# A change to a kernel

A Trainium2 kernel in raw Bass. Each change is traced through the code before it is run; then its result is given, and at the end why.

## The inputs

From the reference program:

~~~python
D_MODEL = 1024
BATCH = 1
SEQ = 2048
DEPTH = 2
CTX_LEN = 256
GRID_W = 64
EPS = 1e-6
N_DIR = 2
W_BRANCH = D_MODEL // 4
D_MIX = 4 * W_BRANCH
ML_HEADS = 4
ML_DH = W_BRANCH // ML_HEADS
ML_CHUNK = 128
DA_HEADS = 4
DA_V = W_BRANCH // DA_HEADS
DA_QK = DA_V // 2
Q_BLOCK = 128
ROPE_BASE = 10000.0
ROPE_AXIS = DA_QK // 2
SSM_HEADS = 4
SSM_P = W_BRANCH // SSM_HEADS
SSM_D_INNER = SSM_HEADS * SSM_P
SSM_GROUPS = 2
SSM_N = 128
SSM_CONV = 3
SSM_CHUNK = 128
SSM_XBC = SSM_D_INNER + 2 * SSM_GROUPS * SSM_N
HG_HEADS = 4
HG_DK = W_BRANCH // HG_HEADS
HG_DV = W_BRANCH // HG_HEADS
HG_CHUNK = 16
D_IN = sum(n for _, n in SEGMENTS)
kernel_name = "hybrid_mlstm_diffattn_ssd_hgrn2_prefix_dit"
F32 = jnp.float32
~~~

The reference program's inputs, by name, type and shape:

~~~text
x: float32 [1, 2048, 1024]
c: float32 [1, 1024]
ctx: float32 [1, 256, 1024]
c_ctx: float32 [1024]
w_mod: float32 [2, 1024, 3072]
b_mod: float32 [2, 3072]
norm_g: float32 [2, 1024]
w_in: float32 [2, 1024, 4632]
w_out: float32 [2, 1024, 1024]
ml_gate_b: float32 [2, 2, 2, 4]
ml_norm_g: float32 [2, 256]
da_lambda: float32 [2, 4, 32]
da_norm_g: float32 [2, 64]
ss_conv_w: float32 [2, 3, 768]
ss_conv_b: float32 [2, 768]
ss_dt_bias: float32 [2, 2, 4]
ss_a_log: float32 [2, 2, 4]
ss_d: float32 [2, 4]
ss_norm_g: float32 [2, 256]
hg_lower: float32 [2, 2, 256]
hg_norm_g: float32 [2, 256]
final_g: float32 [1024]
~~~

## The kernel

This version passes the check below. Parts that the changes do not touch are left out, as marked.

~~~python
from contextlib import ExitStack
import itertools
import math
import numpy as np
import concourse.bass as bass
from concourse import mybir
F32 = mybir.dt.float32
BF16 = mybir.dt.bfloat16
ALU = mybir.AluOpType
ACT = mybir.ActivationFunctionType
AX = mybir.AxisListType
P = 128
D = 1024
SEQ = 2048
CTX = 256
DEPTH = 2
KT = D // P
CT = CTX // P
NT = (SEQ + CTX) // P
# ... lines 20 to 29 left out
OFF = {}
_o = 0
for _n, _w in _SEG:
    OFF[_n] = _o
# ... lines 34 to 37 left out
BLOCKS = [(0, 512), (512, 512), (1024, 272), (1296, 512), (1808, 512), (2320, 512), (2832, 264),
# ... lines 39 to 44 left out
def dram_constants():
# ... lines 46 to 83 left out
    rope = np.zeros((SEQ + CTX, 48), np.float32)
# ... lines 85 to 99 left out
    def then(self, ins):
        self.mark(ins)
        self.wait()
# ... lines 103 to 116 left out
class Kernel:
    def __init__(self, nc, ins, out, preset=()):
# ... lines 119 to 122 left out
        self.st, self.y, self.stream, self.modrow, self.rows = a["st"], a["y"], a["stream"], a["modrow"], a["rows"]
        self.kb = nc.dram_tensor("kb", (NT, 96, P), BF16, kind="ExternalInput" if "kb" in preset else "Internal").ap()
        self.rope = ins["c_rope"].rearrange("(t p) n -> t p n", p=P)
    def sb(self, c, name, shape, dt=F32):
        return c.enter_context(self.nc.sbuf_tensor(f"{self.tag}_{name}", shape, dt))
    def sem(self, c, name):
        return c.enter_context(self.nc.semaphore(f"{self.tag}_{name}"))
    def sems(self, c, names):
        return {n: self.sem(c, n) for n in names.split()}
    def clear(self, sems):
        for s in sems:
            self.nc.gpsimd.sem_clear(s)
        self.nc.all_engine_barrier()
def modulation(k):
# ... lines 137 to 140 left out
    with ExitStack() as c:
# ... lines 142 to 153 left out
        ps = k.bank
        s = k.sems(c, "w_in0 w_in1 small_in sum_mm copied col_mm mod_out row_mm row_out act_step dve_step stored "
                      "sigma_e sc_ready lb_e lb_l")
        with nc.Block() as block:
            @block.sync
            def _(sp):
# ... lines 160 to 175 left out
                for l in range(DEPTH):
                    sp.dma_start(bg[:, l], k.x["b_mod"][l, 2 * D:3 * D].unsqueeze(0).to_broadcast([2, D])).then_inc(s["small_in"], 16)
# ... lines 178 to 194 left out
            def _(act):
# ... lines 196 to 198 left out
                A(t0[:], cc[:], ACT.Exp, scale=-1.0).then_inc(s["sigma_e"], 1)
                act.wait_ge(s["lb_e"], 1)
                A(hd[:, :, :, 2], hd[:, :, :, 1], ACT.Exp).then_inc(s["act_step"], 1)
                act.wait_ge(s["act_step"], 1)
                A(hd[:, :, :, 3], hd[:, :, :, 2], ACT.Ln, bias=1.0).then_inc(s["lb_e"], 1)
                for n in range(NB):
# ... lines 205 to 207 left out
                    A(part[n % 2][:], ps[n % 2][:], ACT.Copy).then_inc(s["copied"], 1)
            @block.vector
            def _(dve):
# ... lines 211 to 228 left out
                for n in range(NB):
                    l, m = n // 6, 4 * (n % 6)
                    dve.wait_ge(s["col_mm"], n + 1)
                    V.tensor_tensor(k.mod[:, l, m:m + 4, :], ps[2 + n % 2][:, 0:8].rearrange("p (m a) -> p m a", a=2),
                                    bm[:, l, m:m + 4].unsqueeze(2).to_broadcast([P, 4, 2]), ALU.add).then_inc(s["mod_out"], 1)
                    if n % 6 >= GATE:
                        o = slice((n % 6 - GATE) * 512, (n % 6 - GATE + 1) * 512)
                        dve.wait_ge(s["row_mm"], 2 * l + n % 6 - GATE + 1)
                        V.tensor_tensor(grow[:, l, o], ps[4 + n % 2][0:2, :], bg[:, l, o], ALU.add).then_inc(s["row_out"], 1)
            @block.tensor
            def _(pe):
# ... lines 240 to 242 left out
                def sums(n):
                    pe.wait_ge(s[f"w_in{n % IN}"], 16 * (n // IN + 1))
                    if n >= 2:
                        pe.wait_ge(s["copied"], n - 1)
                    for q in range(KT):
                        j = q % 4
                        ins = T(ps[n % 2][32 * j:32 * j + 32], sc[:, q], w[n % IN][:, q], start=(q < 4), stop=(q >= 4),
                                skip_group_check=True)
                    ins.then_inc(s["sum_mm"], 1)
                def collect(n):
                    pe.wait_ge(s["copied"], n + 1)
                    if n >= 2:
                        pe.wait_ge(s["mod_out"], n - 1)
                    if n % 6 >= GATE:
                        if n >= 6:
                            pe.wait_ge(s["row_out"], n % 6 - GATE + 1)
                        T(ps[4 + n % 2][0:2, :], pair[:], part[n % 2][:], start=True, stop=True).then_inc(s["row_mm"], 1)
                    for m in range(4):
                        ins = T(ps[2 + n % 2][:, 2 * m:2 * m + 2], part[n % 2][:, m * P:(m + 1) * P], pair[:], start=True, stop=True)
# ... lines 262 to 268 left out
def hold(sp, sem, value, turns):
    sp.wait_ge(sem, value)
    sp.sem_inc(turns, 1)
def layer_input(k, l):
    if l == 0:
        return (k.x["ctx"][0].rearrange("(t p) n -> t p n", p=P), k.x["x"][0].rearrange("(t p) n -> t p n", p=P))
    return k.stream[0:CT], k.stream[CT:NT]
def projection(k, l):
# ... lines 277 to 283 stand in the diff
    order = sorted(gated)
    with ExitStack() as c:
        early = len(k.W)
# ... lines 287 to 289 left out
        u = k.sb(c, "ut", [P, DIN])
        e = [k.sb(c, f"e{b}", [P, 512]) for b in range(2)]
        h = [k.sb(c, f"h{b}", [P, 512]) for b in range(3)]
# ... lines 293 to 298 stand in the diff
        ps = k.bank
        junk = ps[7]
# ... lines 301 to 307 stand in the diff
            for kind, first, n in ((1, 0, 1), (0, 1, (NT - CT) // 2)):
                with eng.Fori(0, n) as i:
                    yield i + first, kind, i * 2
        with nc.Block() as block:
            @block.gpsimd
            def _(gp):
# ... lines 314 to 316 left out
                for r, kind, i in rounds(gp):
                    for b in range(2):
                        gp.wait_ge(s["x_free"], r * 2 + (b + 1))
                        gp.dma_start(xt[b][:], (xc_ if kind else xl)[i + b]).then_inc(s[f"x_in{b}"], 16)
            @block.sync
            def _(sp):
                for n in [f"st{n}" for n in range(10)] + ["st_row0", "st_row1", "st_dt", "st_kk"]:
                    sp.sem_inc(s[n], 16)
                sp.dma_start(ng[:], k.x["norm_g"][l].rearrange("(k p) -> p k", p=P)).then_inc(s["small_in"], 16)
                if l:
                    sp.dma_start(lbr[:].rearrange("p a n -> p (a n)"),
                                 k.rows[l].rearrange("a n -> (a n)").unsqueeze(0).to_broadcast([P, 1024])) \
                        .then_inc(s["small_in"], 16)
                for q in range(early, KT):
# ... lines 331 to 340 stand in the diff
                                hold(sp, s["lf_done"], r * 2 + (b + 1), s["turns"])
                                hold(sp, s["kk_ready"], r * 2 + (b + 1), s["turns"])
                                sp.dma_start(k.u[t, :, OFF["hg_k"]:UW], kk[:]).then_inc(s["st_kk"], 16)
                            if n == 5:
                                continue
                            if n == 6:
                                v = u[:, OFF["ss_xbc"]:OFF["ss_xbc"] + XBC]
                                sp.dma_start(k.xbc[t + 1, 1:P + 1], v).then_inc(s["st6"], 16)
                                sp.dma_start(k.xbc[t, P + 1:P + 2], v[0:1]).then_inc(s["st_row0"], 16)
                                sp.dma_start(k.xbc[t + 2, 0:1], v[P - 1:P]).then_inc(s["st_row1"], 16)
                                sp.dma_start(k.u[t, :, OFF["ss_dt"]:OFF["ss_dt"] + 8],
                                             u[:, OFF["ss_dt"]:OFF["ss_dt"] + 8]).then_inc(s["st_dt"], 16)
                                continue
# ... lines 354 to 359 stand in the diff
                if l:
                    pe.wait_ge(k.w_early, 16 * early)
                for b in range(RING):
                    pe.sem_inc(s[f"bank_free{b}"], 1)
                def turn(r, b):
# ... lines 365 to 367 left out
                    for q in range(KT):
                        ins = nc.tensor.transpose(ps[5 + q // 4][:, (q % 4) * P:(q % 4 + 1) * P],
                                                  xt[b][:, q * P:(q + 1) * P], k.ident[:])
                    ins.then_inc(s["xT_mm"], 1)
                def products(r, b, n):
                    c0, w = BLOCKS[n]
                    pe.wait_ge(s[f"bank_free{n % RING}"], r * 4 + (2 * b + n // RING + 1))
                    for q in range(KT):
                        ins = nc.tensor.matmul(ps[n % RING][:, 0:w], hT[b][:, q], W[q][:, c0:c0 + w],
                                               start=(q == 0), stop=(q == KT - 1))
                    ins.then_inc(s["block_mm"], 1)
# ... lines 379 to 390 left out
            def _(act):
# ... lines 392 to 395 left out
                for r, kind, i in rounds(act):
                    for b in range(2):
                        act.wait_ge(s[f"x_in{b}"], r * 16 + 16 * (1 + k.loaded_before))
# ... lines 399 to 405 left out
                        st.then(nc.scalar.activation(sm[:, 3:4], sm[:, 2:3], ACT.Ln, scale=1.0 / D, bias=epsc[:]))
                        st.then(nc.scalar.activation(sm[:, 4:5], sm[:, 3:4], ACT.Exp, scale=-0.5))
                        nc.scalar.activation(xt[b][:], xt[b][:], ACT.Copy, scale=sm[:, 4:5]).then_inc(s["xn_ready"], 1)
# ... lines 409 to 414 stand in the diff
                            if n in (5, 6):
                                act.wait_ge(s["st_row0"], t * 16 + 16)
                                act.wait_ge(s["st_row1"], t * 16 + 16)
                            if n == 6:
                                act.wait_ge(s["st_dt"], t * 16 + 16)
                            for a, wd, f in plain[n]:
                                ins = nc.scalar.activation(u[:, a:a + wd], bank[:, a - c0:a - c0 + wd], ACT.Copy, scale=f)
                            if plain[n]:
                                ins.then_inc(s["copied"], 1)
                            if n in gated:
                                a, wd, _k = gated[n]
                                g = order.index(n)
                                act.wait_ge(s["e_free"], r * 10 + (b * 5 + g + 1))
                                nc.scalar.activation(e[g % 2 if b == 0 else (g + 1) % 2][:, 0:wd],
# ... lines 429 to 438 stand in the diff
                                nc.scalar.activation(h[1][:], h[0][:], ACT.Ln, bias=1.0).then_inc(s["lf_log"], 1)
                                act.wait_ge(s["lf_key"], r * 2 + (b + 1))
                                act.wait_ge(s["st_kk"], t * 16 + 16)
                                nc.scalar.activation(kk[:], h[2][:], ACT.Exp).then_inc(s["kk_ready"], 1)
                                if l:
                                    act.wait_ge(s["lf_neg2"], r * 2 + (b + 1))
                                    st.then(nc.scalar.activation(h[0][:], h[0][:], ACT.Exp))
# ... lines 446 to 448 left out
            def _(dve):
                st = Steps(dve, s["dve_step"])
                dve.wait_ge(s["small_in"], 16 * (1 + bool(l)))
# ... lines 452 to 455 left out
                def modulate(r, b, kind):
                    dve.wait_ge(s["xT_mm"], r * 2 + (b + 1))
                    dve.sem_inc(s["x_free"], 1)
                    for q in range(KT):
                        ins = nc.vector.tensor_scalar(hT[b][:, q], ps[5 + q // 4][:, (q % 4) * P:(q % 4 + 1) * P],
# ... lines 461 to 463 left out
                for r, kind, i in rounds(dve):
                    modulate(r, 0, kind)
                    for b in range(2):
                        for n in range(10):
# ... lines 468 to 473 stand in the diff
                                dve.wait_ge(s["exp_done"], r * 10 + (b * 5 + g + 1))
                                eb = e[g % 2 if b == 0 else (g + 1) % 2][:, 0:wd]
                                st.then(nc.vector.tensor_scalar(eb, eb, 1.0, None, ALU.add))
                                if how == "sigmoid":
                                    ins = nc.vector.reciprocal(u[:, a:a + wd], eb)
                                else:
                                    st.then(nc.vector.reciprocal(eb, eb))
                                    ins = nc.vector.tensor_tensor(u[:, a:a + wd], bank_of(ps, n)[:, a - c0:a - c0 + wd],
                                                                  eb, ALU.mult)
                                ins.then_inc(s["gated_done"], 1)
                                dve.wait_ge(s["gated_done"], r * 10 + (b * 5 + g + 1))
                                dve.sem_inc(s["e_free"], 1)
# ... lines 486 to 492 stand in the diff
                                st.then(nc.vector.scalar_tensor_tensor(h[1][:], z, 0.0, h[1][:], ALU.min, ALU.subtract))
                                if l:
                                    st.then(nc.vector.tensor_tensor(h[1][:], h[1][:], lbr[:, 0], ALU.add))
# ... lines 496 to 509 left out
def bank_of(ps, n):
    return ps[n % 5]
class Banks:
    def __init__(self, k, c, jobs):
        self.k = k
        self.place, self.per = {}, {}
        for bank, names in jobs.items():
            for i, n in enumerate(names.split()):
                self.place[n] = (bank, i)
            self.per[bank] = len(names.split())
        self.full = {b: k.sem(c, f"bank{b}_full") for b in jobs}
        self.free = {b: k.sem(c, f"bank{b}_free") for b in jobs}
    def __getitem__(self, job):
        return self.k.bank[self.place[job][0]]
# ... lines 524 to 536 left out
    def sems(self):
        return list(self.full.values()) + list(self.free.values())
def gates(k, l):
    nc = k.nc
    with ExitStack() as c:
# ... lines 542 to 567 left out
        ps = k.bank
        s = k.sems(c, "loaded raw_done e_done gate_done row_mm row_copied m_done mt_mm mt_copied end_mm end_copied "
# ... lines 570 to 573 left out
        with nc.Block() as block:
# ... lines 575 to 594 left out
            def _(dve):
# ... lines 596 to 624 left out
                V.tensor_copy(idb[:], k.ident[:]).then_inc(s["m_done"], 1)
# ... lines 626 to 661 left out
            def _(act):
# ... lines 663 to 679 left out
                A(mt[:].rearrange("p t n -> p (t n)"), ps[4][:, 0:NT * 8], ACT.Copy).then_inc(s["mt_copied"], 1)
# ... lines 681 to 697 left out
                A(arg[:, 3], arg[:, 2], ACT.Exp).then_inc(s["a_ready"], 1)
# ... lines 699 to 766 left out
        bk, A = self.bk, self.k.nc.scalar.activation
# ... lines 768 to 770 left out
        ins = A(self.gh[:], b[:, 256:258], ACT.Exp)
# ... lines 772 to 775 left out
        V = self.k.nc.vector
# ... lines 777 to 799 left out
        V, bk, d = self.k.nc.vector, self.bk, self.d
# ... lines 801 to 820 left out
def states(k, l):
    nc = k.nc
    NLOAD = 9
    with ExitStack() as c:
# ... lines 825 to 839 left out
        s = k.sems(c, "consts_in memsets zero_rows in0 in1 tile_done dve_step conv_gp conv_sum conv_exp conv_done "
# ... lines 841 to 844 left out
        with nc.Block() as block:
            @block.sync
            def _(sp):
                sp.sem_inc(s["tile_done"], 2 * ENG)
                sp.dma_start(cw[:].rearrange("p a n -> p (a n)"),
                             k.x["ss_conv_w"][l].rearrange("a n -> (a n)").unsqueeze(0).to_broadcast([P, 3 * XBC])) \
                    .then_inc(s["consts_in"], 16)
                sp.dma_start(cb[:], k.x["ss_conv_b"][l].unsqueeze(0).to_broadcast([P, XBC])).then_inc(s["consts_in"], 16)
                sp.dma_start(tri[:], k.x["c_tri"]).then_inc(s["consts_in"], 16)
# ... lines 854 to 870 left out
            def _(gp):
# ... lines 872 to 877 left out
                gp.wait_ge(s["consts_in"], 48)
# ... lines 879 to 887 left out
            def _(dve):
                V = nc.vector
                st = Steps(dve, s["dve_step"])
                dve.wait_ge(s["consts_in"], 48)
# ... lines 892 to 913 left out
            def _(act):
# ... lines 915 to 920 left out
                for n, t, b in tile_rounds(act, True):
# ... lines 922 to 924 left out
                    A(xe[:], x3[b][:, 0], ACT.Exp, scale=-1.0).then_inc(s["conv_exp"], 1)
# ... lines 926 to 933 left out
            def _(pe):
                bk.credit(pe)
                pe.wait_ge(s["consts_in"], 48)
# ... lines 937 to 945 left out
        k.clear(list(s.values()) + bk.sems())
def per_buffer(n, b, loads):
    return (n - b) * (8 * loads) + 16 * loads
class Turns:
    def __init__(self, k, c, uses):
        self.k, self.bank, self.nth = k, {}, {}
# ... lines 952 to 955 left out
        self.full = {b: k.sem(c, f"bank{b}_full") for b in self.count}
        self.free = {b: k.sem(c, f"bank{b}_free") for b in self.count}
    def __getitem__(self, job):
        return self.k.bank[self.bank[job]]
    def take(self, pe, job):
        if self.nth[job] > 1:
            pe.wait_ge(self.free[self.bank[job]], self.nth[job] - 1)
    def done(self, ins, job):
        ins.then_inc(self.full[self.bank[job]], 1)
    def wait(self, eng, job):
        eng.wait_ge(self.full[self.bank[job]], self.nth[job])
    def release(self, ins, job):
        ins.then_inc(self.free[self.bank[job]], 1)
    def freed(self, eng, job):
        eng.wait_ge(self.free[self.bank[job]], self.nth[job])
    def sems(self):
        return list(self.full.values()) + list(self.free.values())
def skew(a, offset, dims):
    return bass.AP(a.tensor, a.offset + offset, [list(a.ap[0])] + dims)
def mixing(k, l):
# ... lines 976 to 1004 left out
    with ExitStack() as c:
        two = lambda name, shape, dt=F32: [k.sb(c, f"{name}{b}", shape, dt) for b in range(2)]
# ... lines 1007 to 1058 left out
        s = k.sems(c, "consts_in memsets small_ready sel_in in0 in1 in2 hgin0 hgin1 hgin2 pe_done dve_done pool_done "
# ... lines 1060 to 1074 left out
        with nc.Block() as block:
            @block.sync
            def _(sp):
                for o, i in consts:
                    sp.dma_start(o, i).then_inc(s["consts_in"], 16)
# ... lines 1080 to 1085 left out
                for t in TILES:
# ... lines 1087 to 1091 left out
                    sp.dma_start(hg[b][:], u[:, OFF["ss_z"]:UW]).then_inc(s[f"hgin{b}"], 16)
# ... lines 1093 to 1107 left out
            def _(gp):
# ... lines 1109 to 1119 left out
                gp.wait_ge(s["consts_in"], 16 * len(consts))
# ... lines 1121 to 1177 left out
            def _(act):
# ... lines 1179 to 1184 left out
                def drain(job, out, func=ACT.Copy, w=512):
# ... lines 1186 to 1196 left out
                def exps(t, v):
                    n = LEVELS * t + v
                    if v == 0:
# ... lines 1200 to 1202 left out
                        drain(("E", t, 0), f3(Ec[t % 2][:]), ACT.Exp)
# ... lines 1204 to 1207 left out
                    drain(("E", t, v), f3(E[v % 2][:]), ACT.Exp)
                def statistics(t):
# ... lines 1210 to 1223 left out
                    A(rstd[:], rstd[:], ACT.Exp, scale=-0.5).then_inc(s["rstd_ready"], 1)
# ... lines 1225 to 1232 left out
                for t in TILES:
                    for v in range(STEPS):
# ... lines 1235 to 1247 left out
                        if v == 1:
# ... lines 1249 to 1252 left out
                            drain(("sum", t), eh[:], ACT.Exp, w=256)
                            drain(("mlarg0", t), f2(Pm[0][:]), ACT.Exp)
                        if v == 2:
                            drain(("mlarg1", t), f2(Pm[1][:]), ACT.Exp)
                            if t:
                                act.wait_ge(s["Ls_ready"], t)
                            drain(("ssarg0", t), f2(L[0][:]), ACT.Exp)
                        if v == 3:
                            drain(("ssarg1", t), f2(L[1][:]), ACT.Exp)
# ... lines 1262 to 1268 left out
            def _(dve):
                V = nc.vector
                st = Steps(dve, s["dve_step"])
                dve.wait_ge(s["consts_in"], 16 * len(consts))
# ... lines 1273 to 1275 left out
                V.tensor_copy(negb[:], neg[:].unsqueeze(2).to_broadcast([P, 2, H, P])).then_inc(s["small_ready"], 1)
# ... lines 1277 to 1419 left out
            def _(pe):
                T = nc.tensor.matmul
                pe.wait_ge(s["consts_in"], 16 * len(consts))
# ... lines 1423 to 1575 left out
        k.clear(list(s.values()) + bk.sems())
DQ = 32
RG = 4
QG = 4
PTB = 4
PRO = (0, 2, 6)
def attention(k, l):
# ... lines 1583 to 1587 left out
    groups = lat + [(0, CT, list(range(CT)), [(0, CTX)])] * (l == 0)
# ... lines 1589 to 1591 left out
    for x, (g, a) in enumerate(halves):
        first.append(len(steps))
        steps += [(x, i) for i in range(len(groups[g][2]))]
# ... lines 1595 to 1597 left out
    def maxima_of(x):
        nq, chunks = groups[halves[x][0]][1], groups[halves[x][0]][3]
        wide = [(q, 1, a) for q in range(nq) for a, (lo, hi) in enumerate(chunks) if hi - lo > 256]
        narrow = [(q, 2, a) for q in range(0, nq, 2) for a, (lo, hi) in enumerate(chunks) if hi - lo <= 256]
        return [("mx", x, *j, 1 - pr) for j in wide + narrow for pr in range(2)]
# ... lines 1603 to 1618 left out
    for i in SLOTS:
# ... lines 1620 to 1626 left out
            if p == 0 and i in turn:
                uses.append((("turn", turn[i]), next(pair)))
        for job in extras[i]:
            u = next(pair)
# ... lines 1631 to 1646 stand in the diff
        mneg = k.sb(c, "mneg", [P, QG, RG])
        mr = k.sb(c, "mr", [P, QG, RG])
        MM = k.sb(c, "MM", [P, QG, P], BF16)
        MT = two("MT", [P, QG * P], BF16)
        AS = two("AS", [P, 2, QG * P])
        rd = k.sb(c, "rd", [P, QG, RG])
        om = two("om", [P, QG, DH])
        lmp = k.sb(c, "lmp", [P, 2])
        o = two("o", [P, QG, 256])
        sq = k.sb(c, "sq", [P, QG, 256])
        z = two("z", [P, QG, 256])
        ssq = k.sb(c, "ssq", [P, QG * H])
        gr = k.sb(c, "gr", [P, DH])
        lv = k.sb(c, "lv", [P, 4, DQ])
        lm = k.sb(c, "lm", [P, 4])
        eps = k.sb(c, "eps", [P, 1])
# ... lines 1663 to 1685 stand in the diff
                def gate(g):
                    t0, nq = groups[g][0:2]
                    sp.dma_start(z[g % 2][:, 0:nq], k.u[t0:t0 + nq, :, OFF["da_z"]:OFF["da_z"] + 256].rearrange("t p n -> p t n")) \
                        .then_inc(s[f"z_in{g % 2}"], 16)
                for g in range(2):
                    gate(g)
                for g in range(NG):
                    t0, nq = groups[g][0:2]
# ... lines 1694 to 1701 left out
            def _(gp):
# ... lines 1703 to 1710 left out
                def gate(g):
                    nq = groups[g][1]
                    zz = z[g % 2][:, 0:nq].rearrange("p q (h w) -> p (q h) w", h=H)
                    gp.wait_ge(s[f"z_in{g % 2}"], 16 * (g // 2 + 1))
                    st.then(G.tensor_tensor(zz, zz, gr[:].unsqueeze(1).to_broadcast([P, nq * H, DH]), ALU.mult))
                def finished(g):
                    nq = groups[g][1]
# ... lines 1718 to 1721 left out
                    st.then(G.tensor_tensor(heads, heads, ssq[:, 0:nq * H].unsqueeze(2).to_broadcast([P, nq * H, DH]), ALU.mult))
# ... lines 1723 to 1725 left out
                def pieces(x):
                    nq = groups[halves[x][0]][1]
# ... lines 1728 to 1736 left out
                for i in SLOTS:
                    for x in due.get(i, []):
                        pieces(x)
                    if 0 <= i < len(steps) and steps[i][1]:
                        x, n = steps[i]
                        w = groups[halves[x][0]][1] * P
                        for pr in range(2):
                            rs = slice(2 * pr, 2 * pr + 2)
                            for r in (2 * pr, 2 * pr + 1):
# ... lines 1746 to 1750 left out
                            if n > 1:
                                gp.wait_ge(s["added"], added[i - 1] - 1 + pr)
# ... lines 1753 to 1759 left out
                            gate(g + 2)
            @block.vector
            def _(dve):
                V = nc.vector
# ... lines 1764 to 1781 stand in the diff
                dve.wait_ge(s["lam_exp"], 1)
                st.then(V.tensor_tensor(lm[:, 2:3], lm[:, 1:2], lm[:, 0:1], ALU.subtract))
                V.tensor_scalar(lmp[:, 1:2], lm[:, 2:3], lam_init, None, ALU.subtract)
                V.tensor_scalar(gr[:], gr[:], 1.0 - lam_init, None, ALU.mult).then_inc(s["ready"], 1)
                def maxima(x):
                    nq, n = groups[halves[x][0]][1], len(groups[halves[x][0]][3])
# ... lines 1788 to 1793 left out
                for n, (q, a, pr) in enumerate(prologue):
                    lo, hi = groups[0][3][a]
                    dve.wait_ge(s["pro_mm"], n + 1)
                    bank = PRO[n % 3]
                    V.tensor_reduce(mxp[0][:, q, 2 * pr:2 * pr + 2, a],
                                    k.psum[:, 512 * bank:512 * bank + 1024].rearrange("p (r n) -> p r n", r=2)[:, :, 0:hi - lo],
                                    AX.X, ALU.max).then_inc(s["pro_read"], 1)
                dve.wait_ge(s["pro_read"], len(prologue))
                maxima(0)
                def maximum(job):
                    x, q, nn, a, pr = job[1:]
                    lo, hi = groups[halves[x][0]][3][a]
                    for j in range(2):
                        bk.wait(dve, (job, j))
                        bk.release(V.tensor_reduce(mxp[x % 2][:, q:q + nn, 2 * pr + j, a],
                                                   bk[job, j][:, 0:nn * (hi - lo)].rearrange("p (q n) -> p q n", q=nn),
                                                   AX.X, ALU.max), (job, j))
                def sums(job):
                    x = job[1]
                    nq = groups[halves[x][0]][1]
# ... lines 1814 to 1818 left out
                    bk.release(V.tensor_tensor(rd[:, 0:nq].rearrange("p q (j m) -> p (q j) m", m=2), b.rearrange("p (n m) -> p n m", m=2),
                                               lmp[:].unsqueeze(1).to_broadcast([P, nq * 2, 2]), ALU.mult), job)
                def heads(job):
                    x = job[1]
                    g = halves[x][0]
                    nq = groups[g][1]
# ... lines 1825 to 1827 left out
                    for j in range(2):
# ... lines 1829 to 1831 left out
                        st.then(V.tensor_tensor(om[j][:, 0:nq], acc[:, :, 0],
                                                rd[:, 0:nq, 2 * j:2 * j + 1].to_broadcast([P, nq, DH]), ALU.mult))
# ... lines 1834 to 1837 left out
                for i in SLOTS:
# ... lines 1839 to 1845 left out
                    if i - 1 in finish:
                        g = finish[i - 1]
                        nq = groups[g][1]
# ... lines 1849 to 1853 left out
            @block.scalar
            def _(act):
                act.preload_act_table_set(TABLES)
# ... lines 1857 to 1868 stand in the diff
                    bk.release(A(MT[x % 2][:, 0:w], bk["turn", x][:].bitcast(BF16)[:, 0:w], ACT.Copy), ("turn", x))
                def accumulated(x, j):
                    w = groups[halves[x][0]][1] * P
# ... lines 1872 to 1874 left out
                    A(AS[x % 2][:, j, 0:w], k.bank[4 + j][:, 0:w], ACT.Copy).then_inc(s["acc_free"], 1)
                for i in SLOTS:
                    for p in range(2):
                        if 0 <= i < len(steps):
                            w = groups[halves[steps[i][0]][0]][1] * P
# ... lines 1880 to 1882 left out
                            for r in (2 * p, 2 * p + 1):
                                bk.wait(act, ("st", i, r))
                                bk.release(A(PT[i % PTB][:, r, 0:w], bk["st", i, r][:, 0:w], ACT.Exp, scale=scale), ("st", i, r))
# ... lines 1886 to 1889 left out
                    if i in finish:
                        g = finish[i]
                        nq = groups[g][1]
# ... lines 1893 to 1897 left out
                    if i - 2 in finish:
                        g = finish[i - 2]
                        n = groups[g][1] * H
                        act.wait_ge(s["ssq_ready"], g + 1)
                        st.then(A(ssq[:, 0:n], ssq[:, 0:n], ACT.Ln, scale=1.0 / DH, bias=eps[:]))
                        A(ssq[:, 0:n], ssq[:, 0:n], ACT.Exp, scale=-0.5).then_inc(s["rstd_ready"], 1)
# ... lines 1904 to 1916 stand in the diff
                    a0 = halves[x][1]
                    lo, hi = chunks[a]
# ... lines 1919 to 1926 stand in the diff
                        ins = scored(k.bank[PRO[n % 3] + j], 0, q, a, 2 * pr + j)
                    ins.then_inc(s["pro_mm"], 1)
                pe.wait_ge(s["memsets"], 1)
                pe.wait_ge(s["ready"], 1)
                pe.wait_ge(s["v_in"], 16 * NT)
                pe.wait_ge(s["pro_read"], len(prologue))
                def turned(x):
# ... lines 1934 to 1936 left out
                    for q in range(groups[halves[x][0]][1]):
                        ins = nc.tensor.transpose(bk[job][:].bitcast(BF16)[:, q * P:(q + 1) * P], MM[:, q], idb[:])
                    bk.done(ins, job)
                def maximum(job):
                    x, q, nn, a, pr = job[1:]
                    lo, hi = groups[halves[x][0]][3][a]
                    for j in range(2):
                        bk.take(pe, (job, j))
                    for j in range(2):
                        for i in range(nn):
                            ins = scored(bk[job, j], x, q + i, a, 2 * pr + j, i * (hi - lo))
                        bk.done(ins, (job, j))
                def scores(i, p):
                    x, n = steps[i]
                    t0, nq, kts, chunks = groups[halves[x][0]]
# ... lines 1952 to 1955 left out
                    for r in (2 * p, 2 * p + 1):
                        bk.take(pe, ("st", i, r))
                        o_ = bk["st", i, r][:, 0:nq * P]
                        T(o_, QK[rows(r), 2 + a0, kt * P:(kt + 1) * P], QK[rows(r), a0, t0 * P:(t0 + nq) * P], start=True, stop=False)
                def shifted(i, p):
                    x, n = steps[i]
                    nq = groups[halves[x][0]][1]
# ... lines 1963 to 2009 left out
        k.clear(list(s.values()) + bk.sems())
def output(k, l):
# ... lines 2012 to 2018 left out
    with ExitStack() as c:
# ... lines 2020 to 2030 left out
        s = k.sems(c, "w_in gate_in y_in0 y_in1 y_in2 x_in0 x_in1 x_in2 scaled summed normed final stored0 stored1 act_step memsets")
        bk = Turns(k, c, uses)
        xc_, xl = layer_input(k, l)
        with nc.Block() as block:
            @block.sync
            def _(sp):
                wv = k.x["w_out"][l].rearrange("(k p) n -> p k n", p=P)
                def load(n):
# ... lines 2039 to 2045 left out
                    sp.dma_start(x[b][:], xc_[t] if kind else xl[t - CT]).then_inc(s[f"x_in{b}"], 16)
# ... lines 2047 to 2053 left out
                sp.dma_start(fg[:], k.x["final_g"].unsqueeze(0).to_broadcast([P, D])).then_inc(s["gate_in"], 16)
# ... lines 2055 to 2088 left out
            def _(dve):
                V = nc.vector
                dve.wait_ge(s["gate_in"], 48)
                for n, (t, kind) in enumerate(TILES):
# ... lines 2093 to 2101 left out
                    dve.wait_ge(s[f"x_in{n % IN}"], 16 * (n // IN + 1))
# ... lines 2103 to 2109 left out
            def _(act):
# ... lines 2111 to 2121 left out
                def store(n):
# ... lines 2123 to 2125 left out
                    if last:
                        st.then(A(junk[:], o[b][:], ACT.Square, accum_out=sm[b][:, 0:1]))
                        st.then(A(sm[b][:, 1:2], sm[b][:, 0:1], ACT.Ln, scale=1.0 / D, bias=eps[:]))
                        A(sm[b][:, 2:3], sm[b][:, 1:2], ACT.Exp, scale=-0.5).then_inc(s["normed"], 1)
                        act.wait_ge(s["final"], n + 1)
                        act.dma_start(k.out[0].rearrange("(t p) n -> t p n", p=P)[t - CT], o[b][:]).then_inc(s[f"stored{b}"], 16)
# ... lines 2132 to 2142 left out
        k.clear(list(s.values()) + bk.sems())
# ... lines 2144 to 2146 left out
def build(nc, ins, out, phases=None, preset=()):
    k = Kernel(nc, ins, out, preset)
    with ExitStack() as c:
        k.psum = c.enter_context(nc.psum_tensor("psum", [P, BANKS * 512], F32))
        k.bank = [k.psum[:, 512 * i:512 * (i + 1)] for i in range(BANKS)]
        k.ident = k.sb(c, "ident", [P, P])
        k.mod = k.sb(c, "mod", [P, DEPTH, 24, 2])
        k.loaded_before = 0
        k.queue_sems = k.sems(c, "x_in0 x_in1")
        load = k.sem(c, "const_in")
        nc.sync.dma_start(k.ident[:], ins["c_ident"]).then_inc(load, 16)
# ... lines 2158 to 2181 left out
    arrays, ins = {}, {}
    for name, a in [(n, np.ascontiguousarray(inputs[n])) for n in IN_NAMES] + list(dram_constants().items()):
        arrays[f"in_{name}"] = a
        ins[name] = nc.dram_tensor(f"in_{name}", a.shape, mybir.dt.from_np(a.dtype), kind="ExternalInput").ap()
# ... lines 2186 to 2189 left out
~~~

## The check

Each version is built for the chip and then run in the instruction-level simulator with its race detector on. The run must end, and the outputs must be finite and agree with the reference within bounds. A version can fail by a data race, a semaphore race, a deadlock, NaN or inf, wrong values, a read of memory that it has not written, or a refusal by the build. The simulator fills memory that was never written with NaN and refuses most reads of bytes that still belong to an earlier tile. The race detector takes semaphore waits and drains, with what follows from them, as order. Queue order serves between TensorE's matmuls and transposes, except in the row-tile case below; on another engine it does not order a compute instruction's write after an earlier compute instruction's read, whatever the distance. It also counts as data races, when nothing orders them, two engines on one PSUM bank and 32-partition quadrant, reads included; two matmuls from different row tiles of one tiling mode into one bank and quadrant; and two Pool instructions in which different Q7 cores both read or both write the same 16 partitions, the cores being counted from each operand's start partition. A wait on an engine's compute instruction covers its earlier compute instructions. Most reads of SBUF or PSUM bytes last written under another tensor's name are refused, padding included.

## Change 1, to the kernel above

~~~diff
--- before.py
+++ after.py
@@ -277,7 +277,7 @@
     nc = k.nc
     RING = 5
     plain = {0: [(0, 256, 1.0), (256, 256, DH ** -0.5)], 1: [(512, 256, 1.0)], 2: [(1024, 16, 1.0)],
-             3: [(OFF["da_q"], 512, 1.0)], 4: [(OFF["da_v"], 256, 1.0)], 5: [(OFF["ss_xbc"], 512, 1.0)],
+             3: [], 4: [(OFF["da_v"], 256, 1.0)], 5: [(OFF["ss_xbc"], 512, 1.0)],
              6: [(2832, 264, 1.0)], 7: [], 8: [(OFF["hg_f"], 512, 1.0)], 9: [(OFF["hg_i"], 256, 1.0)]}
     gated = {1: (768, 256, "sigmoid"), 2: (1040, 256, "silu"), 4: (OFF["da_z"], 256, "silu"),
              7: (OFF["ss_z"], 512, "silu"), 9: (OFF["hg_z"], 256, "silu")}
@@ -293,6 +293,9 @@
         kk = k.sb(c, "kk", [P, 512])
         lbr = k.sb(c, "lbr", [P, 2, 512]) if l else None
         small = [k.sb(c, f"small{b}", [P, 8]) for b in range(2)]
+        rp = [k.sb(c, f"rp{b}", [P, 3, 16]) for b in range(2)]
+        ra = k.sb(c, "ra", [P, 512])
+        rb = k.sb(c, "rb", [P, 512])
         G = k.sb(c, "G", [P, KT, 2])
         ng = k.sb(c, "ng", [P, KT])
         epsc = k.sb(c, "epsc", [P, 1])
@@ -301,7 +304,7 @@
         s = k.sems(c, "x_free small_in g_ready xn_ready xT_mm hT_ready block_mm act_step dve_step "
                       "exp_done e_free copied gated_done lf_neg lf_log lf_key kk_ready lf_neg2 lf_log2 lf_done "
                       + " ".join(f"bank_free{b}" for b in range(RING)) + " " + " ".join(f"st{n}" for n in range(10))
-                      + " st_row0 st_row1 st_dt st_kk turns")
+                      + " st_row0 st_row1 st_dt st_kk turns rope_in0 rope_in1 rotated")
         own = list(s.values())
         s.update(k.queue_sems)
         def rounds(eng):
@@ -331,10 +334,14 @@
                     sp.dma_start(W[q][:], k.x["w_in"][l, q * P:(q + 1) * P]).then_inc(k.w_in, 16)
                 for r, kind, i in rounds(sp):
                     for b in range(2):
+                        sp.dma_start(rp[b][:].rearrange("p a f -> p (a f)"), k.rope[r * 2 + b]).then_inc(s[f"rope_in{b}"], 16)
+                    for b in range(2):
                         t = r * 2 + b
                         for n, (c0, w) in enumerate(BLOCKS):
                             if plain[n] and n != 8:
-                                hold(sp, s["copied"], r * 18 + (b * 9 + sum(bool(plain[m]) for m in range(n + 1))), s["turns"])
+                                hold(sp, s["copied"], r * 16 + (b * 8 + sum(bool(plain[m]) for m in range(n + 1))), s["turns"])
+                            if n == 3:
+                                hold(sp, s["rotated"], r * 2 + (b + 1), s["turns"])
                             if n in gated:
                                 hold(sp, s["gated_done"], r * 10 + (b * 5 + order.index(n) + 1), s["turns"])
                             if n == 8:
@@ -354,6 +361,8 @@
                             sp.dma_start(k.u[t, :, c0:c0 + w], u[:, c0:c0 + w]).then_inc(s[f"st{n}"], 16)
                 for n in [f"st{n}" for n in range(10) if n != 5] + ["st_row0", "st_row1", "st_dt", "st_kk"]:
                     sp.wait_ge(s[n], 16 * (NT + 1))
+                for b in range(2):
+                    sp.wait_ge(s[f"rope_in{b}"], 8 * NT)
             @block.tensor
             def _(pe):
                 pe.wait_ge(k.w_in, 16 * (KT + (KT - early) * l))
@@ -409,6 +418,8 @@
                     for b in range(2):
                         t = r * 2 + b
                         for n, (c0, w) in enumerate(BLOCKS):
+                            if n == 3:
+                                continue
                             act.wait_ge(s["block_mm"], r * 20 + (b * 10 + n + 1))
                             bank = ps[n % RING]
                             act.wait_ge(s["st6" if n == 5 else f"st{n}"], t * 16 + 16)
@@ -429,10 +440,10 @@
                                                      bank[:, a - c0:a - c0 + wd], ACT.Exp, scale=-1.0) \
                                     .then_inc(s["exp_done"], 1)
                             elif n != 8:
-                                act.wait_ge(s["copied"], r * 18 + (b * 9 + sum(bool(plain[m]) for m in range(n + 1))))
+                                act.wait_ge(s["copied"], r * 16 + (b * 8 + sum(bool(plain[m]) for m in range(n + 1))))
                                 act.sem_inc(s[f"bank_free{n % RING}"], 1)
                             if n == 8:
-                                act.wait_ge(s["copied"], r * 18 + (b * 9 + 8))
+                                act.wait_ge(s["copied"], r * 16 + (b * 8 + 7))
                                 act.sem_inc(s[f"bank_free{n % RING}"], 1)
                                 act.wait_ge(s["lf_neg"], r * 2 + (b + 1))
                                 st.then(nc.scalar.activation(h[0][:], h[0][:], ACT.Exp))
@@ -468,6 +479,21 @@
                             c0, w = BLOCKS[n]
                             if n == 5 and b == 0:
                                 modulate(r, 1, kind)
+                            if n == 3:
+                                lo, w = BLOCKS[n]
+                                four = lambda a: a.rearrange("p (n x f) -> p n x f", x=2, f=16)
+                                cos = rp[b][:, 0].unsqueeze(1).unsqueeze(1).to_broadcast([P, w // 32, 2, 16])
+                                sin = rp[b][:, 1:3].unsqueeze(1).to_broadcast([P, w // 32, 2, 16])
+                                bank = ps[n % RING][:, lo - c0:lo - c0 + w]
+                                dve.wait_ge(s[f"rope_in{b}"], r * 16 + 16)
+                                dve.wait_ge(s["block_mm"], r * 20 + (b * 10 + n + 1))
+                                nc.vector.tensor_tensor(four(ra[:, 0:w]), four(bank), cos, ALU.mult)
+                                nc.vector.tensor_tensor(four(rb[:, 0:w]), skew(bank, 16, [[32, w // 32], [-16, 2], [1, 16]]), sin,
+                                                        ALU.mult).then_inc(s[f"bank_free{n % RING}"], 1)
+                                dve.wait_ge(s[f"bank_free{n % RING}"], r * 4 + (2 * b + 2))
+                                dve.wait_ge(s[f"st{n}"], (r * 2 + b) * 16 + 16)
+                                nc.vector.tensor_tensor(u[:, lo:lo + w], ra[:, 0:w], rb[:, 0:w], ALU.add).then_inc(s["rotated"], 1)
+                                dve.wait_ge(s["rotated"], r * 2 + (b + 1))
                             if n in gated:
                                 a, wd, how = gated[n]
                                 g = order.index(n)
@@ -486,7 +512,7 @@
                                 dve.sem_inc(s[f"bank_free{n % RING}"], 1)
                             if n == 8:
                                 z = u[:, OFF["hg_f"]:OFF["hg_f"] + 512]
-                                dve.wait_ge(s["copied"], r * 18 + (b * 9 + 8))
+                                dve.wait_ge(s["copied"], r * 16 + (b * 8 + 7))
                                 nc.vector.scalar_tensor_tensor(h[0][:], z, -1.0, z, ALU.mult, ALU.min) \
                                     .then_inc(s["lf_neg"], 1)
                                 dve.wait_ge(s["lf_log"], r * 2 + (b + 1))
@@ -1631,16 +1657,12 @@
             uses += [(job, u)] if job[0] == "sm" else [((*job, j), u + j) for j in range(2)]
     added = [2 * (i - x + (n == 0)) for i, (x, n) in enumerate(steps)]
     finish = {last[2 * g + 1] + 6: g for g in range(NG)}
-    prologue = [(q, a, pr) for q in range(QG) for a in range(5) for pr in range(2)]
+    prologue = [(q, a, pr) for a in range(5) for q in range(QG) for pr in range(2)]
     with ExitStack() as c:
         two = lambda name, shape, dt=F32: [k.sb(c, f"{name}{b}", shape, dt) for b in range(2)]
         QK = k.sb(c, "QK", [P, 4, NT * P])
         va = k.sb(c, "va", [P, NT, H, DH])
         xb = [k.sb(c, f"xb{b}", [P, 512]) for b in range(4)]
-        rp = k.sb(c, "rp", [P, NT, 3, 16])
-        ra = two("ra", [P, 512])
-        rb = two("rb", [P, 512])
-        rot = two("rot", [P, 512])
         PT = [k.sb(c, f"PT{b}", [P, RG, QG * P]) for b in range(PTB)]
         SA = two("SA", [P, RG, QG * P])
         mxp = two("mxp", [P, QG, RG, 5])
@@ -1663,23 +1685,22 @@
         idb = k.sb(c, "idb", [P, P], BF16)
         oneb = k.sb(c, "oneb", [P, P], BF16)
         ones = k.sb(c, "ones", [P, DQ])
-        s = k.sems(c, "consts_in memsets rope_in x_in0 x_in1 x_in2 x_in3 v_in rotated key_mm key_copied pro_mm pro_read "
+        s = k.sems(c, "consts_in memsets x_in0 x_in1 x_in2 x_in3 v_in key_mm key_copied pro_mm pro_read "
                       "dve_step act_step pool_step lam_dot lam_exp ready mneg_ready mm_ready pv_done added acc_free sq_ready "
                       "ssq_ready rstd_ready out_ready z_in0 z_in1 stored0 stored1")
         bk = Turns(k, c, uses)
         with nc.Block() as block:
             @block.sync
             def _(sp):
-                sp.dma_start(rp[:].rearrange("p t a f -> p t (a f)"), k.rope.rearrange("t p n -> p t n")).then_inc(s["rope_in"], 16)
-                for t in range(NT):
-                    b = t % 4
-                    if t >= 4:
-                        sp.wait_ge(s["rotated"], t - 3)
-                    sp.dma_start(xb[b][:], k.u[t, :, OFF["da_q"]:OFF["da_q"] + 512]).then_inc(s[f"x_in{b}"], 16)
                 for out_, in_ in ((gr[:], k.x["da_norm_g"][l].unsqueeze(0).to_broadcast([P, DH])),
                                   (lv[:].rearrange("p a n -> p (a n)"),
                                    k.x["da_lambda"][l].rearrange("a n -> (a n)").unsqueeze(0).to_broadcast([P, 4 * DQ]))):
                     sp.dma_start(out_, in_).then_inc(s["consts_in"], 16)
+                for t in range(NT):
+                    b = t % 4
+                    if t >= 4:
+                        sp.wait_ge(s["key_mm"], t - 3)
+                    sp.dma_start(xb[b][:], k.u[t, :, OFF["da_q"]:OFF["da_q"] + 512]).then_inc(s[f"x_in{b}"], 16)
                 for t in range(NT):
                     sp.dma_start(va[:, t], k.u[t, :, OFF["da_v"]:OFF["da_v"] + 256].rearrange("p (h w) -> p h w", h=H)) \
                         .then_inc(s["v_in"], 16)
@@ -1764,18 +1785,6 @@
                 st = Steps(dve, s["dve_step"])
                 dve.wait_ge(s["memsets"], 1)
                 V.tensor_copy(idb[:], k.ident[:])
-                dve.wait_ge(s["rope_in"], 16)
-                f4 = lambda a: a.rearrange("p (n x f) -> p n x f", x=2, f=16)
-                for t in range(NT):
-                    b = t % 4
-                    dve.wait_ge(s[f"x_in{b}"], 16 * (t // 4 + 1))
-                    cos = rp[:, t, 0].unsqueeze(1).unsqueeze(1).to_broadcast([P, 16, 2, 16])
-                    sin = rp[:, t, 1:3].unsqueeze(1).to_broadcast([P, 16, 2, 16])
-                    V.tensor_tensor(f4(ra[t % 2][:]), f4(xb[b][:]), cos, ALU.mult)
-                    st.then(V.tensor_tensor(f4(rb[t % 2][:]), skew(xb[b][:], 16, [[32, 16], [-16, 2], [1, 16]]), sin, ALU.mult))
-                    if t >= 2:
-                        dve.wait_ge(s["key_mm"], t - 1)
-                    V.tensor_tensor(rot[t % 2][:], ra[t % 2][:], rb[t % 2][:], ALU.add).then_inc(s["rotated"], 1)
                 dve.wait_ge(s["consts_in"], 32)
                 st.then(V.tensor_tensor(lv[:, 0:4:2], lv[:, 0:4:2], lv[:, 1:4:2], ALU.mult))
                 V.tensor_reduce(lm[:, 0:2], lv[:, 0:4:2], AX.X, ALU.add).then_inc(s["lam_dot"], 1)
@@ -1857,12 +1866,12 @@
                 A = nc.scalar.activation
                 st = Steps(act, s["act_step"])
                 act.wait_ge(s["memsets"], 1)
+                act.wait_ge(s["lam_dot"], 1)
+                A(lm[:, 0:2], lm[:, 0:2], ACT.Exp).then_inc(s["lam_exp"], 1)
                 for t in range(NT):
                     act.wait_ge(s["key_mm"], t + 1)
-                    A(QK[:, :, t * P:(t + 1) * P], k.bank[t % 4][:].rearrange("p (a n) -> p a n", a=4), ACT.Copy) \
+                    A(QK[:, :, t * P:(t + 1) * P], k.bank[4 + t % 2][:].rearrange("p (a n) -> p a n", a=4), ACT.Copy) \
                         .then_inc(s["key_copied"], 1)
-                act.wait_ge(s["lam_dot"], 1)
-                A(lm[:, 0:2], lm[:, 0:2], ACT.Exp).then_inc(s["lam_exp"], 1)
                 def turned(x):
                     w = groups[halves[x][0]][1] * P
                     bk.wait(act, ("turn", x))
@@ -1904,13 +1913,14 @@
             @block.tensor
             def _(pe):
                 T = nc.tensor.matmul
-                for t in range(NT):
-                    pe.wait_ge(s["rotated"], t + 1)
-                    if t >= 4:
-                        pe.wait_ge(s["key_copied"], t - 3)
-                    for a in range(4):
-                        ins = nc.tensor.transpose(k.bank[t % 4][:, a * P:(a + 1) * P], rot[t % 2][:, a * P:(a + 1) * P], k.ident[:])
-                    ins.then_inc(s["key_mm"], 1)
+                def keys(tiles):
+                    for t in tiles:
+                        pe.wait_ge(s[f"x_in{t % 4}"], 16 * (t // 4 + 1))
+                        if t >= 2:
+                            pe.wait_ge(s["key_copied"], t - 1)
+                        for a in range(4):
+                            ins = nc.tensor.transpose(k.bank[4 + t % 2][:, a * P:(a + 1) * P], xb[t % 4][:, a * P:(a + 1) * P], k.ident[:])
+                        ins.then_inc(s["key_mm"], 1)
                 rows = lambda r: slice(DQ * r, DQ * r + DQ)
                 def scored(out, x, q, a, r, at=0):
                     t0, nq, kts, chunks = groups[halves[x][0]]
@@ -1919,8 +1929,14 @@
                     t = t0 + q
                     return T(out[:, at:at + hi - lo], QK[rows(r), a0, t * P:(t + 1) * P], QK[rows(r), 2 + a0, lo:hi],
                              start=True, stop=True)
-                pe.wait_ge(s["key_copied"], NT)
+                made = CT + QG
+                keys(range(made))
                 for n, (q, a, pr) in enumerate(prologue):
+                    if q == 0 and pr == 0:
+                        ahead = min(NT, groups[0][3][a][1] // P + 4)
+                        keys(range(made, ahead))
+                        made = max(made, ahead)
+                        pe.wait_ge(s["key_copied"], max(CT + QG, groups[0][3][a][1] // P))
                     if n >= 3:
                         pe.wait_ge(s["pro_read"], n - 2)
                     for j in range(2):
~~~

### Trace

1. Hunks in order.
- `plain[3]` becomes empty.
- New SBUF `rp0/rp1` [P,3,16], `ra` and `rb` [P,512]; new semaphores `rope_in0`, `rope_in1`, `rotated`.
- SP loads `rp[b]` twice a round; `copied` counts go from 18/9 to 16/8; a hold on `rotated` precedes block 3's store; a final `rope_in` wait is added.
- ACT skips n == 3; its counts change.
- DVE gets the rotation of block 3 out of bank 3, into `u`.
- Attention: the prologue is reordered with `a` outermost; `rp`, `ra`, `rb`, `rot` go; SP loads constants first and gates `xb` on `key_mm`; DVE's rotation loop goes; ACT copies keys from banks 4 and 5, after the lambda Exp; PE transposes `xb` and interleaves keys with the prologue.

2. Counts of `copied`. Nonempty plain blocks are now 0,1,2,4,5,6,8,9: eight a tile, 16 a round. At n=8 the sum is 7, as in `b * 8 + 7`. For t=0 the waits run 1,2,3,(skip),4,5,6,7,8. For r=8, b=1, n=9 the value is 128+16=144=8*18. SP, ACT and DVE use the same numbers. The holds a tile stay the same number, since `rotated` replaces one `copied`.

3. Bank 3 and its credits. Could a removed ACT release leave PE without a credit? PE waits `bank_free3 >= r*4 + (2*b + n//5 + 1)`. At t=0: the initial 1 admits n=3; DVE's `rb` multiply raises it to 2; n=8 waits 2; ACT's `sem_inc` raises it to 3; t=1 block 3 waits 3. DVE's own wait is `r*4 + 2*b + 2`: 2 at t=0, 4 at t=1, 36 at the last tile (32+4). Each increment follows a `block_mm` that PE issued after waiting for the preceding one, so no two increments compete. ACT's `continue` stands before its release, so block 3 is released once.

4. DVE hazards in the rotation. The `ra` and `rb` multiplies have no wait between them, but write different buffers. The Trainium skill warns that the Vector DRAIN does not make a same-engine read-after-write safe. The add reads both only after `dve.wait_ge(s["bank_free3"], ...)`, which `rb`'s completion meets and which covers `ra` too. The next tile rewrites `ra` after `dve.wait_ge(s["rotated"], r * 2 + (b + 1))`, which completes the add. The bank is released by the second reader, so PE's n=8 write follows both reads. ACT no longer reads block 3 there, and it reads bank 3 at n=8 only after `block_mm`.

5. The `u` columns. DVE writes 1296..1807 after `st3 >= 16*t + 16`; SP primes 16, so t=0 passes at once and t=1 needs tile 0's store. SP stores after `rotated >= t+1`. The final `st3` wait of 16*19 remains.

6. `rp` reuse. SP's round r+1 load of `rp0` comes after both `rotated` holds of round r on the same queue, so the two DVE readers of each buffer are done. DVE waits `r*16+16`: 16, 32, ..., 144; one DMA a buffer a round. The closing `8 * NT` is 144, so nothing is in flight at the clear; `own` is taken before `queue_sems` joins and holds the new names. Index `r*2+b` is the tile number, the same `t` that attention's old `rp[:, t]` used.

7. Operands. Each multiply has one PSUM input and one SBUF input, which the Trainium skill's PSUM page permits (at most one tensor input from PSUM). With `lo == c0`, `bank` is all 512 columns. `skew` gives 16 + 32n - 16x + f: 16..31 at x=0, 0..15 at x=1, at most 511, inside the bank. The cos and sin views are [P,16,2,16], with the shapes that the old loop used. `skew` is defined at module level and resolved when called.

8. Could the in-order queues lock? DVE at block 3 needs PE's block 3, tile t-1's store and this round's rope load. SP reaches that load after finishing the previous round, whose DVE work all precedes. PE's block 3 needs ACT's n=8 release of t-1, which needs only older work. No cycle appears.

9. Space in projection. From the printed widths DIN is 4632 if the last blocks are 512 each: eight fp32 W tiles 148224 bytes, `u` 18528, `e` 4096, `h` 6144, `xt` 8192, `hT` 8192, `kk` 2048, `lbr` 4096, the new buffers 4480, smalls and persistents about 1060. That is about 205060 bytes against some 212992, over 5 KiB below. Several allocation lines are left out, so this total is an inference. Attention only shrinks.

10. Attention key pipeline. PE waits `x_in{t%4}` for 16*(t//4+1), transposes, and raises `key_mm`. SP reloads buffer t%4 at `key_mm >= t-3`, so tile t-4 is read. Bank 4+t%2 is rewritten at `key_copied >= t-1`, so tile t-2 is out. At t=17: `key_copied >= 16`. ACT waits `key_mm >= t+1`. The data in `xb` are already rotated.

11. Does the interleaving read `QK` too early? `keys(range(6))` makes tiles 0..5. Group 0 queries are t0..t0+3, with t0 equal to 2 if latents start after the context, as `CT + QG` has it. For a chunk ending at column hi, PE waits for max(6, hi//128) copies. If hi=768, keys go to tile 9 and the wait is 6; at hi=2304 the limits are 18 and 18. An out-of-order short chunk makes `range(made, ahead)` empty and `made` keeps its maximum. ACT's later copies write other columns of `QK`.

12. Bank collisions. Prologue pairs start at 0, 2, 6, hence banks 0..3, 6, 7; keys use 4 and 5. Each score row group j writes its own bank, reused after `pro_read >= n-2`. Later accumulators in 4 and 5 come after `key_copied >= 18`, reached when the chunks reach column 2304. PE and DVE enumerate one `prologue` list, so the reordered maxima land at the right `a`.

13. Start-up order. ACT now waits `lam_dot` before key copies. DVE reaches it after `memsets` and `consts_in >= 32`, and SP issues those two DMAs first. DVE then waits `lam_exp`, which ACT gives at once. The `idb` copy is still covered by the later `st.then` and `ready` before PE reads it.

14. Forecast: no step leaves an open fault. The riskiest new access is DVE's add of `ra` and `rb`, closed by the wait on `bank_free3` at `r*4 + 2*b + 2`; next is PE's early read of `QK`, closed by its `key_copied` wait. Residual risk lies in left-out allocations and chunk lists. A pass is expected.

Verdict before the run: it passes the check (chance of passing: 86 in 100).

### Result

The version passed the check. It also gave the right result on a Trainium2 chip.

## Why change 1 passed

A near version deadlocked:

~~~text
DeadlockException: Deadlock detected!
simulate(): machine quiescent with 64 timeline(s) still parked — deadlock:
  core 0 I-11364: parked on SemWait { wait: SyncWait { sync_type: semaphore, id: 109, ant_name: Some("attention0_key_mm"), wait_mode: sem_ge_imm, wait_value: Some(9), wait_reg: None }, receive_overhead_ns: 0 }
  core 0 I-11418: parked on SemWait { wait: SyncWait { sync_type: semaphore, id: 159, ant_name: Some("attention0_ready"), wait_mode: sem_ge_imm, wait_value: Some(1), wait_reg: None }, receive_overhead_ns: 8 }
[cut]
~~~

From that version to this one:

~~~diff
--- before.py
+++ after.py
@@ -1867,10 +1867,10 @@
                 st = Steps(act, s["act_step"])
                 act.wait_ge(s["memsets"], 1)
+                act.wait_ge(s["lam_dot"], 1)
+                A(lm[:, 0:2], lm[:, 0:2], ACT.Exp).then_inc(s["lam_exp"], 1)
                 for t in range(NT):
                     act.wait_ge(s["key_mm"], t + 1)
                     A(QK[:, :, t * P:(t + 1) * P], k.bank[4 + t % 2][:].rearrange("p (a n) -> p a n", a=4), ACT.Copy) \
                         .then_inc(s["key_copied"], 1)
-                act.wait_ge(s["lam_dot"], 1)
-                A(lm[:, 0:2], lm[:, 0:2], ACT.Exp).then_inc(s["lam_exp"], 1)
                 def turned(x):
                     w = groups[halves[x][0]][1] * P
~~~

The easiest place to break was attention's start-up, where key transposes now interleave with the prologue. PE transposes later tiles only as the prologue advances, and it stops at `pe.wait_ge(s["pro_read"], n - 2)`. DVE raises `pro_read` only after `dve.wait_ge(s["lam_exp"], 1)`. So `lam_exp` must not depend on all the keys.

This version keeps that with `act.wait_ge(s["lam_dot"], 1)` and the `Exp` ahead of ACT's key loop. SP also issues the two constant loads before any `xb` load that waits on `key_mm`, so `lam_dot` needs no key.

The near version left the `Exp` behind all 18 copies. Its message shows a wait for `key_mm` 9, so eight tiles had been transposed. ACT then needs the ninth, PE needs `pro_read` 1 at n = 3, DVE needs `lam_exp`, and ACT would give that only after tile 17: a cycle. The first parked instruction is likely SP's reload for t = 12, though ACT at t = 8 waits for the same value; the message names no engine. The wait for `attention0_ready` follows, since DVE raises it after `lam_exp`. The rule, in-order engine streams with unmet waits, comes from the code; the message confirms the stall.

The trace in hindsight. Step 13 decided it: it found the `Exp` ahead of the key copies and its inputs free of keys. It did not join this to step 11, where PE's later keys depend on `pro_read` and so on `lam_exp`; step 14 ranked two other accesses as riskiest. Step 9 rested partly on left-out allocations, and step 11 on an assumed t0 and chunk end; the near run's eight tiles suggest that its first chunk gives hi // 128 = 4, so the wait there is 6. The pass settles the space doubt of step 9 and the chunk doubt of step 11 for this build; the separate chip result was right as well.

To carry over. When a producer loop is interleaved with its consumers, check that nothing the consumers need first, such as a small scalar result, sits on another engine's stream behind that whole loop.
